# A change to a kernel

A Trainium2 kernel in Tile. Each change is traced through the code before it is run; then its result is given, and at the end why.

## The inputs

From the reference program:

~~~python
D_MODEL = 2048
BATCH = 1
SEQ = 256
DEPTH = 2
RMS_EPS = 1e-5
HEAD_DIM = 64
SWA_Q_HEADS = (D_MODEL // 2) // HEAD_DIM
SWA_GQA_RATIO = 4
SWA_KV_HEADS = SWA_Q_HEADS // SWA_GQA_RATIO
SWA_GROUP = SWA_Q_HEADS // SWA_KV_HEADS
WINDOW = 128
BLOCK = 128
MLSTM_HEADS = 4
MLSTM_V_DIM = (D_MODEL // 2) // MLSTM_HEADS
MLSTM_QK_DIM = MLSTM_V_DIM // 2
MLSTM_CHUNK = 128
GATE_SOFTCAP = 15.0
FOX_HEAD_DIM = 128
FOX_HEADS = D_MODEL // FOX_HEAD_DIM
FOX_BLOCK = 128
FFN_HIDDEN = -(-(8 * D_MODEL) // (3 * 256)) * 256
EVEN_SIZES = (SWA_Q_HEADS * HEAD_DIM, SWA_KV_HEADS * HEAD_DIM, SWA_KV_HEADS * HEAD_DIM,
              MLSTM_HEADS * MLSTM_QK_DIM, MLSTM_HEADS * MLSTM_QK_DIM,
              MLSTM_HEADS * MLSTM_V_DIM, MLSTM_HEADS * MLSTM_V_DIM,
              MLSTM_HEADS, MLSTM_HEADS)
EVEN_IN = sum(EVEN_SIZES)
EVEN_MIX = SWA_Q_HEADS * HEAD_DIM + MLSTM_HEADS * MLSTM_V_DIM
FOX_IN = sum(FOX_SIZES)
FOX_MIX = FOX_HEADS * FOX_HEAD_DIM
def setup_inputs(seed: int = 0) -> dict:
    key = jax.random.key(seed)
    ks = jax.random.split(key, 18)
    f32 = jnp.float32
    n_even = (DEPTH + 1) // 2
    n_odd = DEPTH // 2
    nrm = lambda k, shape, s: s * jax.random.normal(k, shape, f32)
    return {
        'x': nrm(ks[0], (BATCH, SEQ, D_MODEL), 1.0),
        'norm_mix': 1.0 + nrm(ks[1], (DEPTH, D_MODEL), 0.02),
        'norm_ffn': 1.0 + nrm(ks[2], (DEPTH, D_MODEL), 0.02),
        'norm_final': 1.0 + nrm(ks[3], (D_MODEL,), 0.02),
        'w_in_even': nrm(ks[4], (n_even, D_MODEL, EVEN_IN), D_MODEL ** -0.5),
        'w_out_even': nrm(ks[5], (n_even, EVEN_MIX, D_MODEL), EVEN_MIX ** -0.5),
        'swa_sinks': nrm(ks[6], (n_even, SWA_Q_HEADS), 0.5),
        'mlstm_b_i': nrm(ks[7], (n_even, MLSTM_HEADS), 0.1),
        'mlstm_b_f': jax.random.uniform(ks[8], (n_even, MLSTM_HEADS), f32, 3.0, 6.0),
        'mlstm_head_gain': 1.0 + nrm(ks[9], (n_even, MLSTM_HEADS * MLSTM_V_DIM), 0.02),
        'w_in_odd': nrm(ks[10], (n_odd, D_MODEL, FOX_IN), D_MODEL ** -0.5),
        'fox_b_f': jax.random.uniform(ks[11], (n_odd, FOX_HEADS), f32, 1.0, 4.0),
        'w_out_odd': nrm(ks[12], (n_odd, FOX_MIX, D_MODEL), FOX_MIX ** -0.5),
        'w_gate': nrm(ks[13], (DEPTH, D_MODEL, FFN_HIDDEN), D_MODEL ** -0.5),
        'w_up': nrm(ks[14], (DEPTH, D_MODEL, FFN_HIDDEN), D_MODEL ** -0.5),
        'w_down': nrm(ks[15], (DEPTH, FFN_HIDDEN, D_MODEL), FFN_HIDDEN ** -0.5),
    }
def setup_inputs(seed=0):
    import zlib
    import numpy as np
    out = dict(_drawn_inputs(seed))
    spreads = {}
    factors = {'norm_ffn': 2.854,
     'norm_final': 8.649,
     'swa_sinks': 2.866,
     'mlstm_b_i': 64.0,
     'mlstm_head_gain': 6.388}
    for name, (base, spread) in spreads.items():
        noise = np.random.default_rng([zlib.crc32(name.encode()), seed]).standard_normal(out[name].shape)
        drawn = base * np.exp(spread * noise) if base else spread * noise
        out[name] = __import__('jax').numpy.asarray(drawn.astype(out[name].dtype))
    for name, factor in factors.items():
        out[name] = (out[name] * factor).astype(out[name].dtype)
    return out
~~~

## The kernel

This version passes the check below. Parts that the changes do not touch are left out, as marked.

~~~python
from contextlib import ExitStack
import concourse.bass as bass
import concourse.tile as tile
from concourse import mybir
from concourse._compat import with_exitstack
F32 = mybir.dt.float32
BF16 = mybir.dt.bfloat16
F32R = mybir.dt.float32r
U16 = mybir.dt.uint16
AF = mybir.ActivationFunctionType
ALU = mybir.AluOpType
AX = mybir.AxisListType.X
PSUM = bass.MemoryType.PSUM
DRAM = bass.MemoryType.DRAM
P = 128
D = 2048
S = 256
NT = S // P
KT = D // P
FF = 5632
NB = 512
CK = 2
EPS = 1e-5
NEG = -1.0e30
SWA_H, HD, KVH = 16, 64, 4
ML_H, QK, VD = 4, 128, 256
FOX_H, FD = 16, 128
OFF_QS, OFF_KS = 0, 1024
OFF_QM, OFF_KM, OFF_VM, OFF_OM = 1536, 2048, 2560, 3584
CAP = 15.0
FILL = 16
WARM = 12
ORDER = ((0, 0), (0, 1), (1, 2), (0, 3), (1, 4), (0, 5), (1, 6), (0, 7))
DOWN = {
# ... lines 35 to 37 left out
DOWN_END = ((0, 0), (0, 1), (1, 2), (0, 3), (0, 5), (1, 4), (0, 6), (0, 7))
QK_ORDER = ((0, 0), (0, 1), (1, 2), (0, 4), (1, 3), (0, 5), (1, 6), (0, 7))
V_AT = 8
TURN_QK = (0, 1, 2, 3)
SCORES_AT = -1
HEAD_STEPS = ((0, 1), (0, 2), (0, 1, 3), (2, 1), (0, 3), (1, 2), (2, 3))
TURN_AT = (1, 2, 3, 5)
TURN_DOWN = (2, 3, 4, 6)
MID = 6
MID_DOWN = (4, 5, 5)
RAWS = 4
PARTS = (0, 3, 7, 11)
PASS = ((0, 1, 2, 3), (4, 5, 6), (7, 8, 9, 10))
DOWN_TURNED = ((0, 0), (0, 1), (1, 2), (0, 3), (1, 6), (0, 7), (1, 4), (0, 5))
def mixed_of(order):
    return [p for w, p in order if w]
# ... lines 54 to 74 left out
):
    nc = tc.nc
    sp_ = ctx.enter_context(tc.tile_pool(name="split", bufs=1))
    xh = sp_.tile([P, KT, S], F32R, name="xh")
    xl = sp_.tile([P, KT, S], F32R, name="xl")
    mh = sp_.tile([P, KT, S], F32R, name="mh")
    ml = sp_.tile([P, KT, S], F32R, name="ml")
    wp = ctx.enter_context(tc.tile_pool(name="wp", bufs=6))
    wr = ctx.enter_context(tc.tile_pool(name="wr", bufs=4))
    cp = ctx.enter_context(tc.tile_pool(name="cp", bufs=1))
    sm = ctx.enter_context(tc.tile_pool(name="sm", bufs=2))
    fill = ctx.enter_context(tc.tile_pool(name="fill", bufs=1)).tile([P, FILL], F32, name="fill")
    nc.gpsimd.memset(fill[:, 0:8], 0.0)
    pa = ctx.enter_context(tc.tile_pool(name="pa", bufs=4, space=PSUM))
    pm = ctx.enter_context(tc.tile_pool(name="pm", bufs=4, space=PSUM))
    dp = ctx.enter_context(tc.tile_pool(name="dp", bufs=1, space=DRAM))
    warm = cp.tile([P, 1], F32, name="warm")
# ... lines 92 to 94 left out
    gp = early.enter_context(tc.tile_pool(name="gp", bufs=1))
    xc = gp.tile([P, KT, S], F32, name="xc")
    gT = cp.tile([P, 4 * KT], F32, name="gT")
# ... lines 98 to 101 left out
    def load_raw(w, k0, c0, n, pool=wr, bufs=4):
        raw = pool.tile([P, CK, NB], F32, tag="raw", name="raw", bufs=bufs)
        load[0] = nc.sync.dma_start(
            raw[:, :, 0:n], w[k0 * P : (k0 + CK) * P, c0 : c0 + n].rearrange("(k p) n -> p k n", p=P)
        )
        return raw
    wi = w_in_even[0]
    h = cp.tile([P, NT, D], F32, name="h")
# ... lines 110 to 112 left out
    def load_first(k0):
        raw = wr.tile([P, CK, NB], F32, tag="raw", name="raw", bufs=4)
        for a in range(CK):
            k = k0 + a
            load[0] = nc.sync.dma_start(raw[:, a, :], wi[k * P : (k + 1) * P, OFF_KS : OFF_KS + NB])
        firsts.append(raw)
        ahead.append(raw)
# ... lines 120 to 125 left out
    ones = cp.tile([P, P], F32, name="ones")
    nc.gpsimd.memset(ones, 1.0)
    pw = pm.tile([P, 4, P], F32, tag="pm", name="pw")
    for i in range(WARM):
        nc.tensor.matmul(pw[:, i % 4, :], ones, ones, start=True, stop=True)
    ident = cp.tile([P, P], F32, name="ident")
# ... lines 132 to 135 left out
    upper = cp.tile([P, P], F32, name="upper")
# ... lines 137 to 139 left out
    mhalf = cp.tile([P, 8], F32, name="mhalf")
    nc.gpsimd.memset(mhalf, -0.5)
    bias_g = cp.tile([P, 8], F32, name="bias_g")
    sink = cp.tile([P, SWA_H], F32, name="sink")
    bias_f = cp.tile([P, FOX_H], F32, name="bias_f")
    def small_loads():
        nc.sync.dma_start(bias_g[:, 0:4], mlstm_b_i[0].partition_broadcast(P))
        nc.sync.dma_start(bias_g[:, 4:8], mlstm_b_f[0].partition_broadcast(P))
        nc.sync.dma_start(sink, swa_sinks[0].partition_broadcast(P))
        nc.sync.dma_start(bias_f, fox_b_f[0].partition_broadcast(P))
# ... lines 150 to 157 left out
    def load_chunk(w, k0, c0, n):
        raw = ahead.pop(0) if ahead else load_raw(w, k0, c0, n)
        return split_chunk(raw, n, CK if any(raw is f for f in firsts) else 1)
    def split_chunk(raw, n, parts=1):
        hi = wp.tile([P, CK, NB], F32R, tag="hi", name="hi")
        lo = wp.tile([P, CK, NB], F32R, tag="lo", name="lo")
# ... lines 164 to 176 left out
    def new_acc():
        return [pa.tile([P, NB], F32, tag="acc", name="acc") for _ in range(NT)]
    def run_due(todo, step):
        while todo and todo[0][0] <= step:
            with tc.issue_after(latest[0].ins):
                todo.pop(0)[1]()
    def gemm(acc, lhs, w, c0, n, k_from, k_to, k_all, skew=1, halves=None):
        k0 = k_from
        while k0 < k_to:
            last = k_to == k_all and k0 + skew * CK >= k_all
            chunks = [load_chunk(w, kc, c0, n) for kc in range(k0, k_all if last else k0 + CK, CK)]
            order = [(i, t) for i in range(len(chunks) * CK) for t in range(NT)]
            if last:
                order.sort(key=lambda it: it[1])
            order = [(i, t, acc[t], 0, n, 0) for i, t in order]
            if last and halves:
                head = [it for it in order if it[1] < NT - 1]
                end = [it[0] for it in order if it[1] == NT - 1]
                order = head + [
                    (i, NT - 1, half, a * n // 2, (a + 1) * n // 2, k0) for a, half in enumerate(halves) for i in end
                ]
            for i, t, bank_, c0_, c1_, begins in order:
                k = k0 + i
                hi, lo = (c[:, i % CK, c0_:c1_] for c in chunks[i // CK])
                ah, al = lhs(k)
                ts = slice(t * P, (t + 1) * P)
                o = bank_[:, 0 : c1_ - c0_]
                ends = k == k_all - 1 or bool(halves and t == NT - 1 and not last and k == k_all - skew * CK - 1)
                nc.tensor.matmul(o, ah[:, ts], hi, start=(k == begins), stop=False)
                nc.tensor.matmul(o, ah[:, ts], lo, start=False, stop=False)
                last_mm[0] = nc.tensor.matmul(o, al[:, ts], hi, start=False, stop=ends)
            k0 += len(chunks) * CK
    def x_of(k):
        return xh[:, k, :], xl[:, k, :]
    def m_of(k):
        return mh[:, k, :], ml[:, k, :]
    def project(w, c0, n):
        acc = new_acc()
        gemm(acc, x_of, w, c0, n, 0, KT, KT)
        return acc
    sums = {}
    def square_sum(key, n):
        if n == 0:
            sums[key] = sm.tile([P, NT, 4], F32, tag="ss", name="ss")
        for t in range(NT):
            junk = sm.tile([P, NB], BF16, tag="junk", name="junk", bufs=1)
            nc.scalar.activation(
                junk, h[:, t, n * NB : (n + 1) * NB], AF.Square, accum_out=sums[key][:, t, n : n + 1]
            )
    def rstd(key):
        tot = sm.tile([P, NT], F32, tag="tot", name="tot")
        nc.vector.reduce_sum(tot, sums[key], axis=AX)
        nc.vector.tensor_scalar(tot, tot, 1.0 / D, EPS, op0=ALU.mult, op1=ALU.add)
        r = sm.tile([P, NT], F32, tag="r", name="r")
        last_pow[0] = nc.gpsimd.tensor_tensor(out=r, in0=tot, in1=mhalf[:, 0:NT], op=ALU.pow)
        return r
    def sums_of(room, sh, sl, copies, full=None):
        if full is None:
            full = room.tmp([P, 2, NT, P], "full")
            copies(full.rearrange("p i t q -> p i (t q)"))
        s = room.tmp([P, 4, P], "s4")
        nc.vector.tensor_tensor(out=s[:, 0, :], in0=full[:, 0, 1, :], in1=full[:, 1, 1, :], op=ALU.add)
        nc.vector.tensor_tensor(out=s[:, 1, :], in0=s[:, 0, :], in1=full[:, 0, 0, :], op=ALU.subtract)
        nc.vector.tensor_tensor(out=s[:, 2, :], in0=full[:, 0, 0, :], in1=full[:, 0, 1, :], op=ALU.subtract)
        nc.vector.tensor_tensor(out=s[:, 3, :], in0=full[:, 1, 0, :], in1=s[:, 1, :], op=ALU.subtract)
        split_plain(sh, sl, s)
    def turn_planes(turned, flat):
        if len(turned) == 1:
            nc.sync.dma_start_transpose(turned[0], flat.rearrange("p b n -> p (b n)"))
            return
        for b in range(2):
            nc.sync.dma_start_transpose(turned[b], flat[:, b, :])
    def join_planes(cb, turned):
        for b in range(2):
            one = turned[b] if len(turned) == 2 else turned[0][:, 8 * b : 8 * b + 8, :]
            nc.scalar.copy(
                cb[:, :, b].rearrange("p (k t q) -> p k t q", k=4, t=NT), one.rearrange("p (t k) q -> p k t q", t=NT)
            )
    def turn_scaled(room, idx, n, extra=None):
        hu = h[:, :, n * NB : (n + 1) * NB].bitcast(U16).rearrange("p t (n b) -> p t n b", b=2)
        flat, turned, ct = room.turn_tiles(n % 2)
        for b in range(2):
            nc.scalar.copy(flat[:, b, :].rearrange("p (t n) -> p t n", t=NT), hu[:, :, :, b])
        def start():
            with tc.issue_after(load[0].ins):
                turn_planes(turned, flat)
        def join():
# ... lines 264 to 273 left out
            for half in range(2):
                pair = 2 * n + half
                if extra is None or pair not in mixed_of(ORDER):
                    continue
                m = mixed_of(ORDER).index(pair)
                def copies(full, half=half, pair=pair):
                    for i in range(2):
                        g = gT[:, idx * KT + 2 * pair + i : idx * KT + 2 * pair + i + 1]
                        nc.scalar.mul(full[:, i, :], cols[:, 2 * half + i, :], g)
                sums_of(room, extra[0][:, m, :, :], extra[1][:, m, :, :], copies)
        return start, join
    def split_plain(dst_h, dst_l, src):
        last_split[0] = nc.scalar.copy(dst_h, src)
        nc.vector.tensor_tensor(out=dst_l, in0=src, in1=dst_h.bitcast(F32), op=ALU.subtract)
    def add_out(acc, n):
        for t in range(NT):
            o = h[:, t, n * NB : (n + 1) * NB]
            nc.vector.tensor_tensor(out=o, in0=acc[t], in1=o, op=ALU.add)
    def transpose_many(dst, srcs, ps=(pm, "pm")):
        m = len(srcs)
        pt = ps[0].tile([P, 4, P], F32, tag=ps[1], name="ptm")
        for i, s_ in enumerate(srcs):
            nc.tensor.transpose(pt[:, i, :], s_, ident)
        nc.vector.tensor_copy(dst, pt[:, 0:m, :])
    def attention(sp, q_of, k_of, v_of, dv, scale, bias0, bias1, k_tile, sinks=None, negc=None, s=None, ps=((pm, "pm"), (pm, "pm")), flats=None):
        if s is None:
            whole = sp.tile([P, 4, 3 * P], F32, tag="s", name="s", bufs=2)
            s = [whole[:, a:4:2, :] for a in range(2)]
        for half in range(2):
            hs = slice(half, 4, 2)
            p0 = ps[half][0].tile([P, 2, P], F32, tag=ps[half][1], name="p0")
# ... lines 305 to 310 left out
            p1 = ps[half][0].tile([P, 2, S], F32, tag=ps[half][1], name="p1")
# ... lines 312 to 318 left out
        mx = sm.tile([P, NT, 4], F32, tag="mx", name="mx")
# ... lines 320 to 322 left out
        neg = sm.tile([P, NT, 4], F32, tag="neg", name="neg")
        den = sm.tile([P, NT, 4], F32, tag="den", name="den")
        if sinks is not None:
            sk = sinks[:, None, :].broadcast_to([P, NT, 4])
            nc.vector.tensor_tensor(out=mx, in0=mx, in1=sk, op=ALU.max)
            nc.vector.tensor_scalar(neg, mx, -1.0, None, op0=ALU.mult)
# ... lines 329 to 339 left out
        if sinks is not None:
            es = sm.tile([P, NT, 4], F32, tag="es", name="es")
# ... lines 342 to 344 left out
        rec = sm.tile([P, NT, 4], F32, tag="rec", name="rec")
        nc.vector.reciprocal(rec, den)
        for b in range(NT):
            for j in range(4):
                e = s[j % 2][:, j // 2, parts[b]]
                last_mul[0] = nc.vector.tensor_scalar(e, e, rec[:, b, j : j + 1], None, op0=ALU.mult)
        if sinks is None:
            t01 = sp.tile([P, 6, S], F32, tag="t01", name="t01", bufs=1)
        if flats:
            n = 6 * P
            fu = [f[:, 0:n].bitcast(U16) for f in flats]
            at = t01.rearrange("p g s -> p (g s)") if sinks is None else whole.rearrange("p j n -> p (j n)")
            tu = at.bitcast(U16).rearrange("p (h i q) -> p h i q", h=2, q=P)
            for half in range(2):
                su = s[half].bitcast(U16).rearrange("p j (n b) -> p j n b", b=2)
                for b in range(2):
                    to = fu[half][:, b * n : (b + 1) * n].rearrange("p (j n) -> p j n", j=2)
                    if sinks is None:
                        nc.scalar.copy(to, su[:, :, :, b])
                    else:
                        nc.scalar.copy(to, su[:, :, :, b])
            yield
            with tc.issue_after(load[0].ins):
                for half in range(2):
                    nc.sync.dma_start_transpose(tu[:, half, :, :], fu[half])
            yield
            for half in range(2):
                cb = fu[half].rearrange("p (n b) -> p n b", b=2)
                for b in range(2):
                    nc.scalar.copy(cb[:, :, b].rearrange("p (i q) -> p i q", q=P), tu[:, half, 6 * b : 6 * b + 6, :])
            joined = [f[:, 0:n].rearrange("p (j n) -> p j n", j=2) for f in flats]
            yield
            per = P // dv
            pool, tag = (pa, "acc") if sinks is None else (pm, "pm")
            for q in range(0, 4 // per, 2):
                po = pool.tile([P, 2, S], F32, tag=tag, name="po")
                for i in range(2):
                    for u in range(per):
# ... lines 383 to 385 left out
                        nc.tensor.matmul(o[:, P:S], v_of(j, 1), e[:, S : 3 * P], start=False, stop=True)
                ks = slice(k_tile + q, k_tile + q + 2)
                split_plain(mh[:, ks, :], ml[:, ks, :], po)
            return
        yield
        if sinks is None:
            t0, t1 = t01[:, 0:4, :], t01[:, 4:6, :].rearrange("p a (j q) -> p (a j) q", q=P)
        else:
            t0 = sp.tile([P, 4, S], F32, tag="t0", name="t0", bufs=1)
            t1 = sp.tile([P, 4, P], F32, tag="t1", name="t1", bufs=1)
        for half in range(2):
            pt = pm.tile([P, 2, S], F32, tag="pm", name="pp")
            for jj in range(2):
                j = 2 * half + jj
                for b in range(NT):
                    nc.tensor.transpose(pt[:, jj, b * P : (b + 1) * P], s[j % 2][:, j // 2, b * P : (b + 1) * P], ident)
            nc.scalar.copy(t0[:, 2 * half : 2 * half + 2, :], pt)
        pt = pm.tile([P, 4, P], F32, tag="pm", name="pp1")
        for j in range(4):
            nc.tensor.transpose(pt[:, j, :], s[j % 2][:, j // 2, 2 * P : 3 * P], ident)
        nc.vector.tensor_copy(t1, pt)
        def pv(po, j):
            nc.tensor.matmul(po, v_of(j, 0), t0[:, j, :], start=True, stop=False)
            nc.tensor.matmul(po[:, P : 2 * P], v_of(j, 1), t1[:, j, :], start=False, stop=True)
        yield
        per = P // dv
        for q in range(0, 4 // per, 2):
            po = pm.tile([P, 2, S], F32, tag="pm", name="po")
            for i in range(2):
                for u in range(per):
                    pv(po[u * dv : (u + 1) * dv, i, :], (q + i) * per + u)
            ks = slice(k_tile + q, k_tile + q + 2)
            split_plain(mh[:, ks, :], ml[:, ks, :], po)
    def run_next(pending):
        if pending:
            with tc.issue_after(latest[0].ins):
                pending.pop(0)()
    def out_proj(w, idx, key, extra, room, begun=None, lead=0):
        last = KT - 4
        pending = []
        if lead:
            second = [new_acc() for _ in range(2)]
            gemm(second[0], m_of, w, 2 * NB, NB, 0, lead, KT)
        for n0 in (0, 2):
            if n0 == 0 and begun:
                accs = begun
            else:
                accs = second if lead else [new_acc() for _ in range(2)]
            for i in range(2):
                if n0:
                    for k0 in range(0, last, 4):
                        if i or k0 >= lead:
                            gemm(accs[i], m_of, w, (n0 + i) * NB, NB, k0, k0 + 4, KT)
                        if (k0 or lead) if i else k0 >= lead:
                            run_next(pending)
                gemm(accs[i], m_of, w, (n0 + i) * NB, NB, last, KT, KT)
                add_out(accs[i], n0 + i)
                pending += turn_scaled(room, idx, n0 + i, extra)
# ... lines 444 to 447 left out
    def three(o, ah, al, hi, lo, start, stop):
        nc.tensor.matmul(o, ah, hi, start=start, stop=False)
        nc.tensor.matmul(o, ah, lo, start=False, stop=False)
        nc.tensor.matmul(o, al, hi, start=False, stop=stop)
    def bank(par, name):
        return pm.tile([P, NB], F32, tag="pm", name=name) if par else pa.tile([P, NB], F32, tag="acc", name=name)
    class Room:
        def __init__(self, pool, raws=RAWS, two=None):
            self.pool, self.raws, self.two_ = pool, raws, two
        def raw(self, m, w, k0, c0):
            if self.two_ and m == 0:
                return load_raw(w, k0, c0, NB)
            return load_raw(w, k0, c0, NB, self.pool, self.raws)
        def t4(self):
            return self.pool.tile([P, 2, NB], F32, tag="t4", name="t4", bufs=1)
        def two(self):
            if self.two_:
                self.two_.append(self.two_.pop(0))
                if self.two_[-1] is None:
                    return [wp.tile([P, CK, NB], F32R, tag=tag, name=tag) for tag in ("hi", "lo")]
                return self.two_[-1]
            return [self.pool.tile([P, 2, NB], F32R, tag=tag, name=tag, bufs=2) for tag in ("ht", "lt")]
        def c(self):
            return self.pool.tile([P, 4, NB], F32, tag="c", name="c", bufs=1)
        def tmp(self, shape, name):
            return self.pool.tile(shape, F32, tag="tmp", name=name, bufs=2)
        def turn_tiles(self, odd):
            if odd:
                a, b, ct = (self.pool.tile([P, 2 * NB], F32, tag="raw", name="turn", bufs=self.raws) for _ in range(3))
                flat = a.bitcast(U16).rearrange("p (b n) -> p b n", b=2)
                turned = [b.bitcast(U16).rearrange("p (i q) -> p i q", q=P)]
                return flat, turned, ct
            c = self.c()
            flat = c[:, 2:4, :].bitcast(U16).rearrange("p a n -> p (a n)").rearrange("p (b n) -> p b n", b=2)
            turned = [self.pool.tile([P, 8, P], U16, tag="tmp", name="turned", bufs=2) for _ in range(2)]
            return flat, turned, c[:, 0:2, :].rearrange("p a n -> p (a n)")
    class Inside(Room):
        def __init__(self, pool, raws, two, at):
            super().__init__(pool, raws, two)
            self.at, self.turn = at, 0
        def t4(self):
            return self.at[:, 1, 0 : 2 * NB].rearrange("p (a n) -> p a n", a=2)
        def c(self):
            return self.at[:, 0, :].rearrange("p (a n) -> p a n", a=4)
        def tmp(self, shape, name):
            self.turn = 1 - self.turn
            v = self.at[:, 1, (2 + self.turn) * NB : (3 + self.turn) * NB]
            if len(shape) == 2:
                return v
            if len(shape) == 3:
                return v.rearrange("p (a q) -> p a q", a=shape[1])
            return v.rearrange("p (i t q) -> p i t q", i=shape[1], t=shape[2])
    def sums_from(room, sh, sl, lhs, pair):
        full = room.tmp([P, 2, NT, P], "full")
        for i in range(2):
            a, b = lhs(2 * pair + i)
            nc.vector.tensor_tensor(
                out=full[:, i, :, :].rearrange("p t q -> p (t q)"), in0=a.bitcast(F32), in1=b.bitcast(F32), op=ALU.add
            )
        sums_of(room, sh, sl, None, full)
    def pair_group(room, par, lhs, sums, mats, order, todo=(), row=lambda k: k, late=None):
# ... lines 509 to 511 left out
        kinds = [kind for kind, _ in order]
        t0, t1 = slice(0, P), slice(P, 2 * P)
        for pos, (kind, pair) in enumerate(order):
            k0 = 2 * pair
# ... lines 516 to 535 left out
            with ExitStack() as held:
# ... lines 537 to 543 left out
                hu = wp.tile([P, CK, NB], F32R, tag="hi", name="hi")
                lu = wp.tile([P, CK, NB], F32R, tag="lo", name="lo")
# ... lines 546 to 572 left out
    def ffn(layer, fp, room, pending, sx, sd, key, idx_next=None, key_next=None, finish=None, then=None):
        r = rstd(key)
        def sums_x(pair):
            j = mixed_of(ORDER).index(pair)
            return sx[0][:, j, :, :], sx[1][:, j, :, :]
        par, todo = 0, list(zip(TURN_AT, pending))
        pending = []
        for part, (g0, g1) in enumerate(zip(PARTS, PARTS[1:])):
# ... lines 581 to 583 left out
            for g in PASS[part]:
# ... lines 585 to 600 left out
                turned = [fp.tile([P, 8, P], U16, tag="tmp", name="turned") for _ in range(2)]
# ... lines 602 to 623 left out
            def sums_d(pair):
                j = pair // 2 - 1
                return sd[0][:, j, :, :], sd[1][:, j, :, :]
            def close(acc, n):
                if not end:
                    add_out(acc, n)
                elif idx_next is None:
                    finish(acc, n, gf)
                else:
                    add_out(acc, n)
                    pending.extend(turn_scaled(room, idx_next, n))
                    if n < 2:
                        square_sum(key_next, n)
            gf = None
            wd = w_down[layer][4 * g0 * P : 4 * g1 * P, :]
            for n0 in (0, 2):
                if end and idx_next is None and n0 == 2:
                    for n in (2, 3):
                        acc = new_acc()
                        halves = [pm.tile([P, NB // 2], F32, tag="pm", name="half") for _ in range(2)] if n == 3 else None
# ... lines 644 to 662 left out
                if end and idx_next is None:
                    gf = [fp.tile([P, CK, NB], F32, tag="raw", name="gf", bufs=RAWS) for _ in range(2)]
# ... lines 665 to 677 left out
    def close_layer(layer, w_out, idx, key, begun=None, **rest):
        with tc.tile_pool(name=f"fp{layer}", bufs=2) as fp:
            nd = max(len(mixed_of(o)) for o in DOWN.values())
            sd = [fp.tile([P, nd, 4, P], F32R, name=f"sd{i}", bufs=1) for i in range(2)]
            room = Room(fp)
            pending = out_proj(w_out, idx, key, sx, room, begun, 0 if layer else 4)
            ffn(layer, fp, room, pending, sx, sd, key, **rest)
    def free_halves():
        return [[m[:, k : k + 4, :].rearrange("p (a b) s -> p a (b s)", a=2) for m in (mh, ml)] for k in (8, 12)]
    def fold(plain, c, scales):
        for m in range(2):
            for t in range(NT):
                o, f = c[:, 2 * m + t, :], scales[m][:, t : t + 1]
                nc.scalar.mul(o, o, f)
                nc.vector.scalar_tensor_tensor(out=o, in0=plain[m][t], scalar=f, in1=o, op0=ALU.mult, op1=ALU.add)
    acc0 = new_acc()
    for k0, k1 in ((0, 2), (2, 4), (4, 6), (6, 8), (8, 12), (12, 16)):
        with ExitStack() as order:
# ... lines 696 to 699 left out
        for k in range(k0, k1):
# ... lines 701 to 703 left out
            )
        gemm(acc0, x_of, wi, OFF_KS, NB, k0, k1, KT)
        if k0 == 8:
            with tc.issue_after(load[0].ins):
                nc.sync.dma_start(xc[:, 12:16, :], xt[:, 12:16, :])
    early.close()
    acc1 = new_acc()
    for n in range(4):
        gemm(acc1, x_of, wi, OFF_QS, NB, 4 * n, 4 * n + 4, KT)
        if n == 3:
            with tc.issue_after(load[0].ins):
# ... lines 715 to 719 left out
    with tc.tile_pool(name="ev", bufs=1) as ev:
        dist = ev.tile([P, S], F32, name="dist")
# ... lines 722 to 728 left out
        gain = ev.tile([P, ML_H * VD], F32, name="gain")
        with tc.issue_after(last_pow[0].ins):
            nc.gpsimd.dma_start(gain, mlstm_head_gain[0].partition_broadcast(P))
        def natural(sp, acc, n, name, scale=r):
            t_ = sp.tile([P, NT, n], F32, tag=name, name=name)
            for t in range(NT):
                nc.scalar.mul(t_[:, t, :], acc[t][:, 0:n], scale[:, t : t + 1])
            return t_
        og = ev.tile([P, NT, ML_H * VD], F32, name="og")
        def gate_out(acc, c0, n):
            for t in range(NT):
                o = og[:, t, c0 : c0 + n]
                nc.scalar.activation(o, acc[t][:, 0:n], AF.Sigmoid, scale=r[:, t : t + 1])
                nc.gpsimd.tensor_tensor(out=o, in0=o, in1=gain[:, c0 : c0 + n], op=ALU.mult)
        with tc.tile_pool(name="sw", bufs=1) as sw:
            nk = KVH * HD
            kd = sw.tile([P, NT, KVH, 2, HD], F32, name="kd")
            vs = sw.tile([P, NT, nk], F32, name="vs")
# ... lines 747 to 753 left out
            ks = sw.tile([P, KVH, S], F32, name="ks")
            def turned(dst, src):
                whole = dst.rearrange("p g s -> p (g s)").bitcast(U16)
                flat = whole.rearrange("p (b n) -> p b n", b=2)
                su = src.bitcast(U16)
                for b in range(2):
                    nc.scalar.copy(flat[:, b, :], su.rearrange("p (n b) -> p n b", b=2)[:, :, b])
                room_ = su.rearrange("p (b i q) -> p b i q", b=2, q=P)
                with tc.issue_after(load[0].ins):
                    turn_planes([room_[:, b, :, :] for b in range(2)], flat)
                cb = whole.rearrange("p (n b) -> p n b", b=2)
                for b in range(2):
                    nc.scalar.copy(
                        cb[:, :, b].rearrange("p (g t q) -> p g t q", g=4, t=NT),
                        room_[:, b, :, :].rearrange("p (t g) q -> p g t q", t=NT),
                    )
                return dst
            turned(ks, kd.rearrange("p t g a d -> p (t g a d)"))
            def queries(qn):
                return turned(sw.tile([P, 4, S], F32, tag="qt", name="qt", bufs=1), qn.rearrange("p t n -> p (t n)"))
            def flats_of(g):
                if g not in (0,):
                    return None
                at = (h[:, 0, 0 : 2 * NB], h[:, 0, 2 * NB : 4 * NB]) if g % 2 else (h[:, 1, 0 : 2 * NB], h[:, 1, 2 * NB : 4 * NB])
                return at
            def swa(g, qall):
                qt = qall[:, (g % 2) * 2 : (g % 2) * 2 + 2, :]
                bias = sw.tile([P, 4, S], F32, tag="alibi", name="bias", bufs=2)
                for j in range(4):
                    slope = 2.0 ** (-8.0 * (4 * g + j + 1) / SWA_H)
                    nc.gpsimd.tensor_scalar(bias[:, j, :], dist, -slope, 1.0, op0=ALU.mult, op1=ALU.mult)
                def half_of(j):
                    return slice((j % 2) * HD, (j % 2 + 1) * HD)
                yield from attention(
                    sw,
                    lambda j, b: qt[half_of(j), j // 2, b * P : (b + 1) * P],
                    lambda j: ks[half_of(j), g, :],
                    lambda j, b: vs[:, b, g * HD : (g + 1) * HD],
                    HD,
                    HD**-0.5,
                    bias[:, :, P : 2 * P],
                    bias,
                    2 * g,
                    sinks=sink[:, 4 * g : 4 * g + 4],
                    flats=flats_of(g),
                )
            qn = natural(sw, acc1, NB, "qn")
            qall = queries(qn)
            zero, one = swa(0, qall), swa(1, qall)
            next(zero)
            next(one)
            qacc = new_acc()
            gemm(qacc, x_of, wi, OFF_QS + NB, NB, 0, 8, KT)
            next(zero)
            gemm(qacc, x_of, wi, OFF_QS + NB, NB, 8, 12, KT)
            gemm(qacc, x_of, wi, OFF_QS + NB, NB, 12, KT, KT)
            next(one)
            next(one, None)
            qn = natural(sw, qacc, NB, "qn")
            qall = queries(qn)
            tacc, oacc = new_acc(), new_acc()
            c_t, c_o = OFF_OM + 768, OFF_OM + NB
            gemm(tacc, x_of, wi, c_t, 264, 0, 4, KT)
            next(zero)
            next(zero, None)
            two, three_ = swa(2, qall), swa(3, qall)
            next(two)
            next(three_)
            gemm(tacc, x_of, wi, c_t, 264, 4, KT, KT)
            gemm(oacc, x_of, wi, c_o, 256, 0, 4, KT)
            next(two)
            gemm(oacc, x_of, wi, c_o, 256, 4, 8, KT)
            next(two, None)
            gemm(oacc, x_of, wi, c_o, 256, 8, KT, KT)
            acc = tacc
            gates = ev.tile([P, NT, 8], F32, name="gates")
            for t in range(NT):
# ... lines 831 to 837 left out
            nlf = ev.tile([P, NT, 4], F32, name="nlf")
# ... lines 839 to 841 left out
            with tc.issue_after(ln_.ins):
                gate_out(oacc, NB, 256)
            oacc = new_acc()
            gemm(oacc, x_of, wi, OFF_OM, NB, 0, 4, KT)
            next(three_)
            gemm(oacc, x_of, wi, OFF_OM, NB, 4, 6, KT)
            next(three_, None)
            pu = pm.tile([P, NB], F32, tag="pm", name="pu")
            for c in range(NT):
# ... lines 851 to 854 left out
            ut = ev.tile([4, 2 * P + 1], F32, name="ut")
            nc.vector.tensor_copy(ut, pu[0:4, 0 : 2 * P + 1])
            mt = ev.tile([4, S], F32, name="mt")
            edge = ev.tile([4, 42], F32, name="edge")[:, 0:2]
# ... lines 859 to 865 left out
            )
            gemm(oacc, x_of, wi, OFF_OM, NB, 6, 10, KT)
        pn = pm.tile([P, NB], F32, tag="pm", name="pn")
        for c in range(NT):
# ... lines 870 to 874 left out
        nat = ev.tile([P, 3, NT, 4], F32, name="nat")
        nc.vector.tensor_copy(nat.rearrange("p a c h -> p (a c h)"), pn[:, 0:24])
        un = ev.tile([P, NT, 4], F32, name="un")
        nc.vector.tensor_tensor(out=un, in0=ig, in1=nat[:, 0, :, :], op=ALU.add)
        ex = ev.tile([P, 4, 4], F32, name="ex")
# ... lines 880 to 882 left out
        nc.scalar.activation(ex, ex, AF.Exp)
        gemm(oacc, x_of, wi, OFF_OM, NB, 10, 14, KT)
        scratch_m = dp.tile([ML_H, S], F32, name="scratch_m")
        nc.gpsimd.dma_start(scratch_m, mt)
        with tc.tile_pool(name="mp", bufs=1) as mp:
            s0 = [mp.tile([P, len(mixed_of(QK_ORDER)), 4, P], F32R, name=f"s0{i}") for i in range(2)]
            dt_ = mp.tile([P, ML_H, NT, P], F32, name="dt_")
            qmt, kmt = (mp.tile([P, ML_H, S], F32, name=nm) for nm in ("qmt", "kmt"))
            ce = mp.tile([P, ML_H, VD + 1], F32, name="ce")
            ve = mp.tile([P, NT, ML_H, VD + 1], F32, name="ve")
# ... lines 893 to 904 left out
            for j, pair in enumerate(mixed_of(QK_ORDER)):
                sums_from(room, s0[0][:, j, :, :], s0[1][:, j, :, :], x_of, pair)
            def sums_m(pair):
                j = mixed_of(QK_ORDER).index(pair)
                return s0[0][:, j, :, :], s0[1][:, j, :, :]
            gemm(oacc, x_of, wi, OFF_OM, NB, 14, KT, KT)
            gate_out(oacc, 0, NB)
            rq = sm.tile([P, NT], F32, tag="rq", name="rq")
            nc.vector.tensor_scalar(rq, r, QK**-0.5, None, op0=ALU.mult)
            plain, c = pair_group(room, 1, x_of, sums_m, [(wi, OFF_QM), (wi, OFF_KM)], QK_ORDER)
            fold(plain, c, (rq, r))
            qm, km = c[:, 0:2, :], c[:, 2:4, :]
# ... lines 917 to 920 left out
            ):
                whole = dst.rearrange("p g s -> p (g s)").bitcast(U16)
                flat = whole.rearrange("p (b n) -> p b n", b=2)
                turned = room_[:, 0 : 2 * NB].bitcast(U16).rearrange("p (b i q) -> p b i q", b=2, q=P)
                for b in range(2):
                    nc.scalar.copy(flat[:, b, :].rearrange("p (t n) -> p t n", t=NT), cu[:, 2 * m : 2 * m + 2, :, b])
                def start(flat=flat, turned=turned):
                    with tc.issue_after(load[0].ins):
                        turn_planes([turned[:, b, :, :] for b in range(2)], flat)
                def join(whole=whole, turned=turned):
                    cb = whole.rearrange("p (n b) -> p n b", b=2)
                    for b in range(2):
                        nc.scalar.copy(
                            cb[:, :, b].rearrange("p (g t q) -> p g t q", g=4, t=NT),
                            turned[:, b, :, :].rearrange("p (t g) q -> p g t q", t=NT),
                        )
                starts.append(start)
                joins.append(join)
            qsc = mp.tile([P, ML_H, QK], F32, name="qsc")
            kw = mp.tile([P, ML_H, QK], F32, name="kw")
# ... lines 941 to 944 left out
            qst = mp.tile([P, ML_H, P], F32, name="qst")
            def mlstm(hh):
                pc = bank(0, "pc")
                nc.tensor.matmul(pc[:, 0 : VD + 1], kw[:, hh, :], ve[:, 0, hh, :], start=True, stop=True)
                nc.vector.tensor_copy(ce[:, hh, :], pc[:, 0 : VD + 1])
                yield
                hv = mp.tile([P, NT, VD], F32, tag="hv", name="hv", bufs=2)
                st = sm.tile([P, 4, NT], F32, tag="st", name="st")
                for c in range(NT):
# ... lines 954 to 964 left out
                    junk = sm.tile([P, NB], BF16, tag="junk", name="junk", bufs=1)
# ... lines 966 to 1021 left out
            def fill_in(count):
                for _ in range(count):
                    if fillers:
                        m, k = fillers.pop(0)
                        gemm(begun0[m], m_of, w_out_even[0], m * NB, NB, k, k + 2, KT)
            fill_in(1)
            for c in range(NT):
                pq = pa.tile([P, ML_H, P], F32, tag="acc", name="pq")
# ... lines 1030 to 1041 left out
    late = ctx.enter_context(tc.tile_pool(name="late", bufs=1))
    sx = [late.tile([P, len(mixed_of(ORDER)), 4, P], F32R, name=f"sx{i}") for i in range(2)]
    wi1 = w_in_odd[0]
    VT = 2 * FD
# ... lines 1046 to 1048 left out
    FIRST_ODD = [(0, 0, NB, k) for k in range(0, 8, 2)] + [(1, 14 * FD, VT + FOX_H, k) for k in range(0, 8, 2)]
    FIRST_ODD += [(0, 0, NB, k) for k in (8, 10)]
    def first_values(pending):
        for acc, c0, n, k0 in FIRST_ODD:
            gemm((vacc0, tacc1)[acc], x_of, wi1, c_v + c0, n, k0, k0 + 2, KT)
            if (acc, k0) == (0, 10):
                with tc.issue_after(latest[0].ins):
                    square_sum("m1", 2)
                    square_sum("m1", 3)
            if (acc, k0) in ((0, 4), (0, 6), (1, 4), (0, 10)):
                run_next(pending)
    close_layer(0, w_out_even[0], 2, "f0", begun=begun0, idx_next=1, key_next="m1", then=first_values)
    r1 = rstd("m1")
    with tc.tile_pool(name="od", bufs=1) as od:
        def nat1(acc, n, name, bufs=1):
            t_ = od.tile([P, NT, n], F32, tag=name, name=name, bufs=bufs)
            for t in range(NT):
                nc.scalar.mul(t_[:, t, :], acc[t][:, 0:n], r1[:, t : t + 1])
            return t_
# ... lines 1068 to 1071 left out
        fg = od.tile([P, NT, FOX_H], F32, name="fg")
# ... lines 1073 to 1082 left out
        nl = od.tile([P, NT, FOX_H], F32, name="nl")
# ... lines 1084 to 1093 left out
        def sums_q(pair):
            j = mixed.index(pair)
            return sx[0][:, j, :, :], sx[1][:, j, :, :]
        pc = pm.tile([P, NB], F32, tag="pm", name="pcf")
# ... lines 1098 to 1100 left out
        negc = od.tile([P, NT, FOX_H], F32, name="negc")
        nc.vector.tensor_copy(negc.rearrange("p t h -> p (t h)"), pc[:, 0 : 2 * FOX_H])
        pr = pm.tile([P, NB], F32, tag="pm", name="prf")
# ... lines 1104 to 1106 left out
        negct = od.tile([FOX_H, S], F32, name="negct")
        nc.vector.tensor_copy(negct, pr[0:FOX_H, 0:S])
        scratch = dp.tile([FOX_H, S], F32, name="scratch")
        nc.gpsimd.dma_start(scratch, negct)
        last_join = [None]
        def turn_heads(c, places):
            cu = c.bitcast(U16).rearrange("p a (n b) -> p a n b", b=2)
            heads, starts, joins = [], [], []
            for m, turned in enumerate(places):
                a = od.tile([P, 4, S], F32, tag=("qt", "kt")[m], name="heads", bufs=2)
# ... lines 1117 to 1120 left out
                def start(flat=flat, turned=turned):
                    with tc.issue_after(load[0].ins):
                        turn_planes(turned, flat)
                def join(au=au, turned=turned):
                    cb = au.rearrange("p (n b) -> p n b", b=2)
                    for b in range(2):
                        last_join[0] = nc.scalar.copy(
                            cb[:, :, b].rearrange("p (g t q) -> p g t q", g=4, t=NT),
                            turned[b].rearrange("p (t g) q -> p g t q", t=NT),
                        )
# ... lines 1131 to 1134 left out
        def place(tile_):
            v = tile_.bitcast(U16)
            return [v[:, b * 2 * NB : (b + 1) * 2 * NB].rearrange("p (i q) -> p i q", q=P) for b in range(2)]
        def small_places():
            return [od.tile([P, 8, P], U16, tag="tmp", name="turned", bufs=2) for _ in range(2)]
        def attend(i, heads, s, ps, flats=None):
            qt, kt = heads
            cb1 = od.tile([P, 4, S], F32, tag="cb1", name="cb1", bufs=1)
            nc.gpsimd.dma_start(cb1, scratch[4 * i : 4 * i + 4, :].partition_broadcast(P))
            cb0 = od.tile([P, 4, P], F32, tag="cb0", name="cb0", bufs=1)
# ... lines 1145 to 1149 left out
            def v_of(j, b):
                if i == 3 and j >= 2:
                    return vtail[:, b, (j - 2) * FD : (j - 1) * FD]
                return vn[:, b, j * FD : (j + 1) * FD]
# ... lines 1154 to 1168 left out
        def begin(m, k0, k1):
            gemm(begun[m], m_of, w_out_odd[0], m * NB, NB, k0, k1, KT)
        begun = {}
        todo, heads = [], None
        for i in range(4):
# ... lines 1174 to 1178 left out
            if i == 0:
                t0 = od.tile([P, 6, S], F32, tag="t01", name="turn0", bufs=1)[:, 0:4, :]
# ... lines 1181 to 1185 left out
            spare = [
                od.tile([P, CK, NB], F32, tag="raw", name="s", bufs=2)
# ... lines 1188 to 1195 left out
            def values(k0, k1):
                gemm(vacc, x_of, wi1, c_v + i * NB, w, k0, k1, KT)
# ... lines 1198 to 1220 left out
            def values_of(i=i, gen=gen, vacc=vacc):
                next(gen, None)
                vns[i] = nat1(vacc, NB, "vn")
# ... lines 1224 to 1238 left out
    fs = cp.tile([P, NT, 5], F32, name="fs")
    ft = cp.tile([P, 3, NT], F32, name="ft")
    def finish(acc, n, gf, halves=None):
        gn_ = gf[n // CK][:, n % CK, :]
        for t in range(NT):
# ... lines 1244 to 1248 left out
            for a in range(pieces):
# ... lines 1250 to 1252 left out
                junk = sm.tile([P, NB], BF16, tag="junk", name="junk", bufs=1)
# ... lines 1254 to 1276 left out
_INS = [
# ... lines 1278 to 1294 left out
_OUTS = [((1, S, D), "float32")]
def kernel(**inputs):
# ... lines 1297 to 1307 left out
    for name in _INS:
        a = _np.ascontiguousarray(inputs[name])
        arrays[f"in_{name}_dram"] = a
        args.append(
            nc.dram_tensor(f"in_{name}_dram", a.shape, _mybir.dt.from_np(a.dtype), kind="ExternalInput").ap()
        )
    for i, (shape, dtype) in enumerate(_OUTS):
        dt = _mybir.dt.from_np(_np.dtype(dtype))
        args.append(nc.dram_tensor(f"out_{i}_dram", shape, dt, kind="ExternalOutput").ap())
# ... lines 1317 to 1321 left out
~~~

## The check

Each version is built for the chip and then run in the instruction-level simulator with its race detector on. The run must end, and the outputs must be finite and agree with the reference within bounds. A version can fail by a data race, a semaphore race, a deadlock, NaN or inf, wrong values, a read of memory that it has not written, or a refusal by the build. The simulator fills memory that was never written with NaN and refuses most reads of bytes that still belong to an earlier tile. Tile gives a tile its slot at its first write; tiles of one tag take their slots in the order in which the code first writes them, while other ready work may be reordered; a deadlock over slots is found when the kernel is built. The race detector takes semaphore waits and drains, with what follows from them, as order. Queue order serves between TensorE's matmuls and transposes, except in the row-tile case below; on another engine it does not order a compute instruction's write after an earlier compute instruction's read, whatever the distance. It also counts as data races, when nothing orders them, two engines on one PSUM bank and 32-partition quadrant, reads included; two matmuls from different row tiles of one tiling mode into one bank and quadrant; and two Pool instructions in which different Q7 cores both read or both write the same 16 partitions, the cores being counted from each operand's start partition. A wait on an engine's compute instruction covers its earlier compute instructions. Most reads of SBUF or PSUM bytes last written under another tensor's name are refused, padding included.

## Change 1, to the kernel above

~~~diff
--- before.py
+++ after.py
@@ -348,21 +348,23 @@
             for j in range(4):
                 e = s[j % 2][:, j // 2, parts[b]]
                 last_mul[0] = nc.vector.tensor_scalar(e, e, rec[:, b, j : j + 1], None, op0=ALU.mult)
+        wide = sinks is None or k_tile < 4
         if sinks is None:
             t01 = sp.tile([P, 6, S], F32, tag="t01", name="t01", bufs=1)
         if flats:
             n = 6 * P
             fu = [f[:, 0:n].bitcast(U16) for f in flats]
-            at = t01.rearrange("p g s -> p (g s)") if sinks is None else whole.rearrange("p j n -> p (j n)")
+            if wide and sinks is not None:
+                t01 = sp.tile([P, 6, S], F32, tag="t01", name="t01", bufs=1)
+            at = (t01.rearrange("p g s -> p (g s)") if wide else whole.rearrange("p j n -> p (j n)"))
             tu = at.bitcast(U16).rearrange("p (h i q) -> p h i q", h=2, q=P)
+            if sinks is not None:
+                yield
             for half in range(2):
                 su = s[half].bitcast(U16).rearrange("p j (n b) -> p j n b", b=2)
                 for b in range(2):
                     to = fu[half][:, b * n : (b + 1) * n].rearrange("p (j n) -> p j n", j=2)
-                    if sinks is None:
-                        nc.scalar.copy(to, su[:, :, :, b])
-                    else:
-                        nc.scalar.copy(to, su[:, :, :, b])
+                    nc.scalar.copy(to, su[:, :, :, b])
             yield
             with tc.issue_after(load[0].ins):
                 for half in range(2):
@@ -391,8 +393,8 @@
         if sinks is None:
             t0, t1 = t01[:, 0:4, :], t01[:, 4:6, :].rearrange("p a (j q) -> p (a j) q", q=P)
         else:
-            t0 = sp.tile([P, 4, S], F32, tag="t0", name="t0", bufs=1)
-            t1 = sp.tile([P, 4, P], F32, tag="t1", name="t1", bufs=1)
+            t01 = sp.tile([P, 6, S], F32, tag="t01", name="t01", bufs=1)
+            t0, t1 = t01[:, 0:4, :], t01[:, 4:6, :].rearrange("p a (j q) -> p (a j) q", q=P)
         for half in range(2):
             pt = pm.tile([P, 2, S], F32, tag="pm", name="pp")
             for jj in range(2):
@@ -772,7 +774,7 @@
             def queries(qn):
                 return turned(sw.tile([P, 4, S], F32, tag="qt", name="qt", bufs=1), qn.rearrange("p t n -> p (t n)"))
             def flats_of(g):
-                if g not in (0,):
+                if g not in (0, 2, 3):
                     return None
                 at = (h[:, 0, 0 : 2 * NB], h[:, 0, 2 * NB : 4 * NB]) if g % 2 else (h[:, 1, 0 : 2 * NB], h[:, 1, 2 * NB : 4 * NB])
                 return at
@@ -802,29 +804,31 @@
             zero, one = swa(0, qall), swa(1, qall)
             next(zero)
             next(one)
-            qacc = new_acc()
-            gemm(qacc, x_of, wi, OFF_QS + NB, NB, 0, 8, KT)
+            qacc = project(wi, OFF_QS + NB, NB)
             next(zero)
-            gemm(qacc, x_of, wi, OFF_QS + NB, NB, 8, 12, KT)
-            gemm(qacc, x_of, wi, OFF_QS + NB, NB, 12, KT, KT)
             next(one)
             next(one, None)
             qn = natural(sw, qacc, NB, "qn")
             qall = queries(qn)
             tacc, oacc = new_acc(), new_acc()
             c_t, c_o = OFF_OM + 768, OFF_OM + NB
+            two, three_ = swa(2, qall), swa(3, qall)
             gemm(tacc, x_of, wi, c_t, 264, 0, 4, KT)
             next(zero)
-            next(zero, None)
-            two, three_ = swa(2, qall), swa(3, qall)
+            gemm(tacc, x_of, wi, c_t, 264, 4, 8, KT)
             next(two)
             next(three_)
-            gemm(tacc, x_of, wi, c_t, 264, 4, KT, KT)
+            next(zero)
+            gemm(tacc, x_of, wi, c_t, 264, 8, KT, KT)
+            next(zero, None)
             gemm(oacc, x_of, wi, c_o, 256, 0, 4, KT)
             next(two)
+            next(three_)
             gemm(oacc, x_of, wi, c_o, 256, 4, 8, KT)
+            next(two)
+            gemm(oacc, x_of, wi, c_o, 256, 8, KT, KT)
+            next(two)
             next(two, None)
-            gemm(oacc, x_of, wi, c_o, 256, 8, KT, KT)
             acc = tacc
             gates = ev.tile([P, NT, 8], F32, name="gates")
             for t in range(NT):
@@ -842,6 +846,7 @@
             with tc.issue_after(ln_.ins):
                 gate_out(oacc, NB, 256)
             oacc = new_acc()
+            next(three_)
             gemm(oacc, x_of, wi, OFF_OM, NB, 0, 4, KT)
             next(three_)
             gemm(oacc, x_of, wi, OFF_OM, NB, 4, 6, KT)
~~~

### Trace

1. The diff, in order:
- `attention`: adds `wide = sinks is None or k_tile < 4`.
- `attention`, flats branch: a wide call with sinks takes tag `t01` (bufs=1) as the transpose target instead of `whole` (tag `s`, bufs=2).
- `attention`: adds one `yield` before the split copies when sinks are given. Two identical copy branches become one.
- `attention`, plain branch: tags `t0` and `t1` become views of one `t01`.
- `flats_of`: groups 2 and 3 now use `h`.
- Driver: `project` replaces three partial gemms, and the `next` calls and the creation of `two, three_` move among the gemms for `tacc` and `oacc`.

2. The yields are counted first. In the old code a flats call with sinks stops after the split copies (a), after the transposes (b) and after the joins (c), then ends. The old driver gives `zero` three plain `next` calls and one with `None`. The plain path stops twice, and `one` gets two calls plus one with `None`. Both counts agree with no unseen yield in lines 329 to 344. The new flats path has stops Y0, a, b, c and end, which makes five calls.
- `zero`: `next(zero)` before `project` is Y0, after it a, after `tacc` 0-4 b, after `next(three_)` c, and then `next(zero, None)` ends it. Five.
- `one`: plain, three calls, unchanged.
- `two`: Y0 after `tacc` 4-8, a after `oacc` 0-4, b after 4-8, c after 8-KT, then the `None` call. Five.
- `three_`: Y0, a after `next(two)`, b after the second `oacc = new_acc()`, c after its gemm 0-4, then `next(three_, None)`. Five.

No StopIteration arises, and no output part is skipped.

3. Tag `s`, two slots. Does `two` need a slot that `zero` still holds at its own Y0? The first writes are in the order zero, one, two, three. Old `zero` kept `whole` until its joins because `at` lay in it. New `zero` has k_tile 0, so `wide` is true and `at` is `t01`. Its last access to `s` is `nc.scalar.copy(to, su[:, :, :, b])` at stop a, issued after `project` and before `next(two)`. The last access by `one` is its PE transposes, also earlier. Slots for `two` and `three_` therefore free by work that precedes them.

4. Tag `t01`, one slot. `zero` calls `tile()` at its Y0, while `one` calls it later. The first write for `one` is `nc.scalar.copy(t0[:, 2 * half : 2 * half + 2, :], pt)` on its second `next`. The first write for `zero` is the DMA transpose at b, after `tacc` 0-4. Could the earlier `tile()` call reserve the slot and lock `one` out? A slot goes to a tile at its first write, so `one` has it first. `next(one, None)` issues its PV matmuls, the last readers, before the transposes for `zero`. The target then waits for the release, and no cycle forms. `zero` returns inside the flats branch and does not reach the second allocation.

5. Shapes of `t01`. It is [P, 6, 256] F32, that is 1536 words or 3072 u16 per partition. The view with h=2, q=128 gives i=12. Each `fu` is 768 words, 1536 u16, which is 12 blocks of 128. `whole` has 4*384 = 1536 words, so both targets match in size. In the plain branch `t01[:, 0:4, :]` is the old t0, and `t01[:, 4:6, :]` as (a j) q is 4 by 128, the old t1. Space: t0 took 4096 bytes and t1 2048; `t01` takes 6144. The pool does not grow.

6. For groups 2 and 3, k_tile is 4 and 6, so `wide` is false and `at` is `whole`. Are the split reads of `s` finished before the transposes overwrite it? They read the same tile that the transposes write, so Tile sees a write after read and makes the DMA wait on ScalarE. The `issue_after(load[0].ins)` edge only adds queue order. Each half writes its own 12 blocks while both halves have already been copied to `fu`. This is the layout `zero` used before.

7. Bytes in `h`. Group 0 uses `h[:, 1, ...]`, group 2 the same, group 3 `h[:, 0, ...]`. Does `two` overwrite `zero`'s joined planes? The PV reads for `zero` are issued at `next(zero, None)`. Stop a of `two` comes after `oacc` 0-4, later in the code and on the same tile, so its copies wait for those matmuls. The overwrite is ordered.

8. Is `h[:, 0]` free when `three_` writes it? Lines 110-112 and 715-719, which may load or read `h`, are left out. What is printed: `natural` already uses `r` for the first queries, so any sum from `h` that feeds `r` precedes. `Inside.c` takes `self.at[:, 0, :]` viewed as four of NB, and `tmp` reaches column 2048 of `at[:, 1]`, a shape that `h` fits; the construction is not printed. A residual held in `h[:, 1]` would already be destroyed by the old group 0, so `h` is scratch in this span at least in that half. For half 0 no printed line between `flats_of` and the end of `three_` reads it. `three_` ends before `mp` opens. The unseen reload remains a small risk.

9. PV for groups 2 and 3: per = 2, q = 0 only, `po` in pool pm, outputs to `mh[:, 4:6, :]` and `mh[:, 6:8, :]`. `joined` is written in full before the matmuls read it: six blocks per half and per byte plane cover the 768 words. The values equal those of the PE path, since the bytes are split and rejoined exactly.

10. PSUM. `acc1` and `qacc` fill the four pa slots; `tacc` takes those freed by `natural` on `acc1`, and `oacc` those of `qacc`. The first-write order tacc, then oacc is unchanged. The later `oacc` waits for readers of `tacc` or of the first `oacc`, which are issued earlier. For pm, scores and `po` are evacuated within their own steps, so no tile is held across a yield. `project` issues the same K chunks; accumulation still begins at k 0 and ends at k 15.

11. Small tiles. `mx`, `neg`, `den`, `es` and `rec` serve the softmax, which finishes before Y0, so two buffers suffice. `alibi` has two slots, and the score work that takes the bias is in the first step. `qt` has one slot: the second `turned` follows the first steps of `zero` and `one`. The generators are lazy, so creating `two, three_` earlier writes nothing.

12. More DMA transposes now run, all from `nc.sync`. The Trainium skill's DMA page warns of two transposing streams in flight together; SP issues all of these, one stream. The destination is SBUF, the dtype is 2-byte, and 128 partitions is a multiple of 16, which that page requires. The Fox path has `wide` true and sinks None, so it gets neither the new yield nor a new target.

13. Weighing: no certain fault was found. The riskiest new access is the transpose for `zero` into the single `t01` slot that `one` used, closed by `next(one, None)` preceding the third `next(zero)`. The remaining doubt is the unseen use of `h[:, 0]`, and scheduling over slots. The forecast is a pass.

Verdict before the run: it passes the check (chance of passing: 80 in 100).

### Result

The version passed the check.

## Why change 1 passed

A near version produced NaN or inf:

~~~text
NonfiniteError: h_98 has 55 nan elements, 0.1678466796875%
~~~

From that version to this one:

~~~diff
--- before.py
+++ after.py
@@ -359,4 +359,6 @@
             at = (t01.rearrange("p g s -> p (g s)") if wide else whole.rearrange("p j n -> p (j n)"))
             tu = at.bitcast(U16).rearrange("p (h i q) -> p h i q", h=2, q=P)
+            if sinks is not None:
+                yield
             for half in range(2):
                 su = s[half].bitcast(U16).rearrange("p j (n b) -> p j n b", b=2)
@@ -804,4 +806,5 @@
             next(one)
             qacc = project(wi, OFF_QS + NB, NB)
+            next(zero)
             next(one)
             next(one, None)
@@ -814,14 +817,16 @@
             next(zero)
             gemm(tacc, x_of, wi, c_t, 264, 4, 8, KT)
-            next(zero)
             next(two)
             next(three_)
+            next(zero)
             gemm(tacc, x_of, wi, c_t, 264, 8, KT, KT)
             next(zero, None)
             gemm(oacc, x_of, wi, c_o, 256, 0, 4, KT)
             next(two)
+            next(three_)
             gemm(oacc, x_of, wi, c_o, 256, 4, 8, KT)
             next(two)
             gemm(oacc, x_of, wi, c_o, 256, 8, KT, KT)
+            next(two)
             next(two, None)
             acc = tacc
~~~

The place most easily broken is the storage shared by groups 0 and 2. `flats_of` gives both `h[:, 1, 0 : 2 * NB]` and `h[:, 1, 2 * NB : 4 * NB]`. The joined weights of `zero` stay there until its PV matmuls, which only `next(zero, None)` issues.

In the near version the split copies ran in the first `next(two)`, without the added `yield`. Its third `next(zero)` joined the planes, then `next(two)` wrote its u16 planes over them, and only then did `next(zero, None)` read them as F32. Tile orders accesses as the code issues them, so the late read got the new bytes. Random u16 halves read as F32 include NaN patterns.

The message fits: 55 of 0.1678466796875% is 32768 elements, 128 partitions by 256 F32 words. That is the size of the S-wide part of `joined` in `h`, beside the printed `e[:, S : 3 * P]`. The matmul with that operand is left out, so the exact instruction is likely, not named.

With `if sinks is not None: yield`, the first `next(two)` stops before the copies. They are issued at the second `next(two)`, after `next(zero, None)`. The added `next` calls supply the fifth call that `zero`, `two` and `three_` then need. The deciding rule, the order of issue onto shared bytes, comes from the code; the message shows its effect.

On a chip. No chip run of this version is shown, and a pass in the simulator leaves that open.

The trace in hindsight. Step 7 decided it: PV of `zero` "issued at `next(zero, None)`", with stop a of `two` later, is exactly the order the near version lacked. The count of five calls in step 2 also holds on recounting. Step 13 named the `t01` slot as the riskiest access, while the near version broke in `h`. Step 8 rested on left-out lines for `h[:, 0]`, and steps 10 and 11 partly on left-out lines of `attention`; the pass settles those doubts for the simulator, and the slot order of step 4.

To carry over. When generators that share storage are interleaved differently, list for each `next` what it writes and reads, and check that the last read by the first owner is issued before the next owner's first write; dependency tracking preserves the written order even when that order is wrong.
